# A change to a kernel

A Trainium2 kernel in raw Bass. Each change is traced through the code before it is run; then its result is given, and at the end why.

## The inputs

From the reference program:

~~~python
D_MODEL = 4096
BATCH = 1
SEQ = 256
DEPTH = 1
D_MIX = D_MODEL
W_CONV = D_MIX // 2
CONV_GROUPS = 16
CONV_K = 3
N_HEADS = 16
HEAD_DIM = (D_MIX - W_CONV) // N_HEADS
N_KV = 4
GQA = N_HEADS // N_KV
W_ATT = N_HEADS * HEAD_DIM
W_KV = N_KV * HEAD_DIM
L_CMP = 32
D_CMP = 16
L_SLC = 64
N_SEL = 16
N_LOCAL = 2
WIN = 512
Q_BLOCK = 128
SEL_Q_CHUNK = 32
N_BRANCH = 3
DEEPNORM_ALPHA = (2 * DEPTH) ** 0.25
DEEPNORM_BETA = (8 * DEPTH) ** -0.25
LN_EPS = 1e-5
NEG = -1e30
BIG = 1e9
SPLIT_SIZES = (W_CONV, W_CONV, W_CONV, W_CONV,
               W_ATT,
               W_KV, W_KV, W_KV, W_KV, W_KV, W_KV,
               W_ATT,
               N_HEADS * N_BRANCH)
N_IN = sum(SPLIT_SIZES)
kernel_name = "hymba_conv_nsa_deepnorm"
_drawn_inputs = setup_inputs
def setup_inputs(seed: int = 0) -> dict:
    key = jax.random.key(seed)
    ks = jax.random.split(key, 12)
    f32 = jnp.float32
    def nrm(k, shape, s):
        return jax.random.normal(k, shape, f32) * s
    return {
        "x": nrm(ks[0], (BATCH, SEQ, D_MODEL), 1.0),
        "w_in": nrm(ks[1], (DEPTH, D_MODEL, N_IN), D_MODEL ** -0.5),
        "conv_w": nrm(ks[2], (DEPTH, CONV_K, W_CONV), CONV_K ** -0.5),
        "cmp_pos_k": nrm(ks[3], (DEPTH, L_CMP, HEAD_DIM), 0.2),
        "cmp_w1_k": nrm(ks[4], (DEPTH, L_CMP * HEAD_DIM, HEAD_DIM), (L_CMP * HEAD_DIM) ** -0.5),
        "cmp_w2_k": nrm(ks[5], (DEPTH, HEAD_DIM, HEAD_DIM), HEAD_DIM ** -0.5),
        "cmp_pos_v": nrm(ks[6], (DEPTH, L_CMP, HEAD_DIM), 0.2),
        "cmp_w1_v": nrm(ks[7], (DEPTH, L_CMP * HEAD_DIM, HEAD_DIM), (L_CMP * HEAD_DIM) ** -0.5),
        "cmp_w2_v": nrm(ks[8], (DEPTH, HEAD_DIM, HEAD_DIM), HEAD_DIM ** -0.5),
        "w_out": nrm(ks[9], (DEPTH, D_MIX, D_MODEL), D_MIX ** -0.5 * DEEPNORM_BETA),
        "ln_g": 1.0 + nrm(ks[10], (DEPTH, D_MODEL), 0.02),
        "ln_b": nrm(ks[11], (DEPTH, D_MODEL), 0.02),
    }
def setup_inputs(seed=0):
    import zlib
    import numpy as np
    out = dict(_drawn_inputs(seed))
    spreads = {}
    factors = {'cmp_pos_k': 8.0,
     'cmp_w1_k': 5.151,
     'cmp_w2_k': 5.103,
     'cmp_pos_v': 5.001,
     'ln_g': 2.853,
     'ln_b': 2.87}
    for name, (base, spread) in spreads.items():
        noise = np.random.default_rng([zlib.crc32(name.encode()), seed]).standard_normal(out[name].shape)
        drawn = base * np.exp(spread * noise) if base else spread * noise
        out[name] = __import__('jax').numpy.asarray(drawn.astype(out[name].dtype))
    for name, factor in factors.items():
        out[name] = (out[name] * factor).astype(out[name].dtype)
    return out
~~~

## The kernel

This version passes the check below. Parts that the changes do not touch are left out, as marked.

~~~python
from contextlib import ExitStack
import numpy as np
import concourse.bass as bass
from concourse import mybir
F32 = mybir.dt.float32
F32R = mybir.dt.float32r
BF16 = mybir.dt.bfloat16
ALU = mybir.AluOpType
ACT = mybir.ActivationFunctionType
AX = mybir.AxisListType
P = 128
D = 4096
T = 256
TT = T // P
KT = D // P
W = 512
WC = 2048
HD = 128
NKV = 4
GQA = 4
WKV = NKV * HD
LC, DC = 32, 16
NC = T // DC - LC // DC + 1
SCALE = float(HD) ** -0.5
ALPHA = 2.0 ** 0.25
EPS = 1e-5
NEG = -1e30
C_H, C_BG, C_CG, C_ZC, C_Q = (WC * i for i in range(5))
C_KCMP = 5 * WC
C_VCMP = C_KCMP + WKV
C_KV = C_VCMP + WKV
C_ZA = C_KV + 4 * WKV
C_GATE = C_ZA + WC
NG = 48
GK = 2
GC = KT // GK
RING = 4
AHEAD = RING - 1
MLP_K = GC + 10
GATE0 = 2 * GC + 4
MLP_V = GATE0 + 3
PRO = GATE0 + 8
XP = 8
CH = 7
TURN = CH * GC
OUT0 = PRO + NKV * TURN
NOUT = D // W
LAST = OUT0 + NOUT * GC
assert TURN % RING == 0 and GC % RING == 0
ZA, KV, Q, H, CG, ZC, BG = range(CH)
PAIR = (1, 0, 1, 0, 1, 0, 2)
I_CMP, I_S, I_T, I_V, PERIOD = 54, 56, 60, 63, 10
I_U = CH * GC - 14
COLS = {ZA: C_ZA, Q: C_Q, H: C_H, CG: C_CG, ZC: C_ZC, BG: C_BG}
FW = 1024
FIN = T // P * D // FW
FIN_T = FIN // TT
FIN_POOL = (0, 1, 2, 5)
FIN_DVE = tuple(i for i in range(FIN) if i not in FIN_POOL)
class Signal:
    def __init__(self, sem, per=0, before=0):
        self.sem, self.per, self.before = sem, per, before
    def at(self, g, k):
        return g * self.per + (self.before + k)
def chunk_done(g, c):
    return g * TURN + (PRO + GC * (c + 1))
def landed_at(n, g=0, per=TURN):
    first, twice = PRO + KV * GC, GC // RING
    if n >= OUT0:
        extra, again = NKV * twice, 0
    else:
        extra, again = min(max((n - first) // RING + 1, 0), twice), twice
    return g * (16 * (per // RING + again)) + 16 * (n // RING + 1 + extra)
def over_keys(m):
    return m[:, :, :].rearrange("p r (t a) -> p (r t) a", a=1).to_broadcast([P, GQA * TT, NC])
def build(nc, x, w_in, conv_w, pos_k, w1_k, w2_k, pos_v, w1_v, w2_v, w_out, ln_g, ln_b, out):
# ... lines 77 to 79 left out
    with ExitStack() as ctx:
        top = [(nc.sbuf_base + 31) // 32 * 32]
        def region(kib):
            at = top[0]
            top[0] += int(kib * 1024)
            return at
        def place(name, shape, dt, at):
            return nc.alloc_sbuf_tensor_at(name, shape, dt, offset=at)
        def own(name, shape, dt):
            size = int(np.prod(shape[1:])) * (2 if dt == BF16 else 4)
            return place(name, shape, dt, region((size + 31) // 32 * 32 / 1024))
        r_x = region(64)
        xt_hi = place("xt_hi", [P, KT, T], F32R, r_x)
        xt_lo = place("xt_lo", [P, KT, T], F32R, r_x + 32 * 1024)
        y = place("y", [P, TT, D], F32, r_x)
        gamma = place("gamma", [P, D], F32, r_x + 32 * 1024)
        beta = place("beta", [P, D], F32, r_x + 48 * 1024)
        r_m = region(64)
        mix_hi = place("mix_hi", [P, KT, T], F32R, r_m)
        mix_lo = place("mix_lo", [P, KT, T], F32R, r_m + 32 * 1024)
        x_tok = place("x_tok", [P, TT, D], F32, r_m)
        a_tok = place("a_tok", [P, 2, 2, TT, W], F32, r_m)
        a_t = place("a_t", [P, 2, 2, 2, NKV, T], F32R, r_m + 32 * 1024)
# ... lines 103 to 105 left out
        r_s = top[0]
# ... lines 107 to 150 left out
        x_res = [place(f"x_res{i}", [P, TT, W], F32, r_s + 4096 * i) for i in range(2)]
        stats = place("stats", [P, TT, NOUT, 6], F32, r_s + 8192)
        mv = place("mv", [P, TT, 2], F32, r_s + 9 * 1024)
        eps = place("eps", [P, 1], F32, r_s + 9 * 1024 + 64)
        std = place("std", [P, TT], F32, r_s + 9 * 1024 + 128)
        rstd = place("rstd", [P, TT], F32, r_s + 9 * 1024 + 192)
        shift = place("shift", [P, TT], F32, r_s + 9 * 1024 + 256)
        bank = [ctx.enter_context(nc.psum_tensor(f"bank{i}", [P, W], F32)) for i in range(8)]
        def sem(name):
            return ctx.enter_context(nc.semaphore(name))
        landed = [sem(f"landed{i}") for i in range(RING)]
        s_hi = sem("s_hi")
        s_lo = sem("s_lo")
        s_used = sem("s_used")
# ... lines 165 to 213 left out
        res_in = [sem(f"res_in{i}") for i in range(2)]
        norm_in = sem("norm_in")
        y_sum = sem("y_sum")
        y_stat = sem("y_stat")
        out_tile0 = sem("out_tile0")
        mv_in, std_in = sem("mv_in"), sem("std_in")
        rstd_in, shift_in = sem("rstd_in"), sem("shift_in")
        n_scaled, n_gamma = sem("n_scaled"), sem("n_gamma")
        n_out_v, n_out_p = sem("n_out_v"), sem("n_out_p")
        stored = sem("stored")
        small = 16 * (1 + 2 * (P // DC + 1))
        block = ctx.enter_context(nc.Block())
        def as_f32(ap):
            return ap.bitcast(F32)
        def a_block(i, part, b):
            h, g0 = b // 2, b % 2 * 2
            src = bank[4 + b][:, :].rearrange("p (g t) -> p g t", g=2)
            return a_t[:, i, h, part, g0:g0 + 2, 0:T - h * DC], src[:, :, h * DC:T]
        @block.sync
        def _(sp):
            def load(slot, src, shape):
                k, c = shape
                dst = raw[slot][:, 0:k * c].rearrange("p (k c) -> p k c", k=k)
                sp.dma_start(dst, src).then_inc(landed[slot], 16)
            def rows(w, r0, n, c0, width):
                return w[bass.ds(r0, n * P), bass.ds(c0, width)].rearrange("(k p) c -> p k c", p=P)
            def first_loads(n):
# ... lines 241 to 258 left out
            for n in range(RING, PRO):
                sp.wait_ge(s_lo, n - AHEAD)
                first_loads(n)
            with sp.Fori(0, NKV) as g:
                for c in range(CH):
                    with sp.Fori(0, GC // RING) as j:
                        for k in range(RING):
                            n = PRO + c * GC + k
                            sp.wait_ge(s_lo, g * TURN + j * RING + (n - AHEAD))
                            r0 = j * (RING * GK * P) + k * GK * P
                            if c == KV:
# ... lines 270 to 278 left out
            with sp.Fori(0, NOUT) as c:
                for half in range(2):
                    with sp.Fori(0, GC // RING // 2) as j:
                        for k in range(RING):
                            n = OUT0 + half * GC // 2 + k
                            sp.wait_ge(s_lo, c * GC + j * RING + (n - AHEAD))
                            r0 = j * (RING * GK * P) + ((1 - half) * WC + k * GK * P)
                            load(n % RING, rows(w_out, r0, GK, c * W, W), (GK, W))
            for i in range(FIN):
                t, c0 = divmod(i * FW, D)
                if i in FIN_POOL:
                    sp.wait_ge(n_out_p, FIN_POOL.index(i) + 1)
                else:
                    sp.wait_ge(n_out_v, FIN_DVE.index(i) + 1)
                sp.dma_start(out[t * P:(t + 1) * P, c0:c0 + FW], y[:, t, c0:c0 + FW]).then_inc(stored, 16)
            sp.wait_ge(stored, 16 * FIN)
        @block.gpsimd
        def _(pool):
            pool.memset(ident[:, :], 0.0).then_inc(s_pool, 1)
            pool.memset(causal[:, :], 0.0).then_inc(s_pool, 1)
            pool.memset(c_neg[:, :, :], 0.0).then_inc(s_pool, 1)
            pool.memset(c_ok[:, :, :], 1.0).then_inc(s_pool, 1)
            pool.memset(fold[:, :], 0.0).then_inc(s_pool, 1)
            pool.wait_ge(s_pool, 5)
            pool.affine_select(out=ident[:, :], in_=ident[:, :], compare_op=ALU.not_equal, fill=1.0,
                               base=0, pattern=[[-1, P]], channel_multiplier=1).then_inc(s_const, 1)
            pool.affine_select(out=causal[:, :], in_=causal[:, :], compare_op=ALU.is_ge, fill=NEG,
                               base=0, pattern=[[-1, P]], channel_multiplier=1).then_inc(s_const, 1)
            for m, fill in ((c_neg, NEG), (c_ok, 0.0)):
                pool.affine_select(out=m[:, :, :], in_=m[:, :, :], compare_op=ALU.is_ge, fill=fill,
                                   base=-(LC - 1), pattern=[[P, TT], [-DC, NC]],
                                   channel_multiplier=1).then_inc(s_const, 1)
            pool.wait_ge(s_const, 4)
            pool.tensor_copy(ident_b[:, :], ident[:, :]).then_inc(s_const, 1)
            for i in range(2):
                for a in range(P // DC):
                    pool.dma_start(pos_sb[a * DC:(a + 1) * DC, i],
                                   pos[i].rearrange("(h b) d -> b h d", h=2)).then_inc(s_small, 16)
                pool.dma_start(w2_sb[:, i], w2[i]).then_inc(s_small, 16)
            pool.dma_start(conv_rows[:, :], conv_w.rearrange("k (b c) -> (k b) c", c=P)
                           ).then_inc(s_small, 16)
            for i in range(2):
                for part in range(2):
                    pool.memset(as_f32(a_t[:, i, 1, part, :, T - DC:T]), 0.0).then_inc(a_pad, 1)
            for half in range(2):
                pool.wait_ge(s_const, 5 + half)
                pool.affine_select(out=fold[:, :], in_=fold[:, :], compare_op=ALU.not_equal, fill=1.0,
                                   base=-half * (P // 2), pattern=[[-1, P // 2]], channel_multiplier=1
                                   ).then_inc(s_const, 1)
            pool.wait_ge(kc_in, 1)
            pool.wait_ge(vc_in, 1)
            pool.wait_ge(gates_in, 1)
            pool.wait_ge(taps_in, 1)
            with pool.Fori(0, NKV) as g:
                pool.wait_ge(cv.sem, cv.at(g, 0))
                for dst, src in ((kc_g[:, :], kc[:, bass.ds(g, 1), :]),
                                 (vc_g[0:NC, :], vc[0:NC, bass.ds(g, 1), :])):
                    pool.tensor_copy(dst, src.rearrange("p a n -> p (a n)")).then_inc(group_in.sem, 1)
                pool.tensor_copy(taps_g[:, :, :], taps[:, :, bass.ds(g * 4, 4)]).then_inc(group_in.sem, 1)
                pool.tensor_copy(gates_g[:, :, :], gates[:, :, bass.ds(g * (3 * GQA), 3 * GQA)]
                                 ).then_inc(group_in.sem, 1)
            pool.wait_ge(s_used, OUT0)
            for dst, src in ((gamma, ln_g), (beta, ln_b)):
                pool.dma_start(dst[:, :], src.to_broadcast([P, D])).then_inc(norm_in, 16)
            with pool.Fori(0, NOUT // 2) as c2:
                for b in range(2):
                    pool.wait_ge(y_sum, c2 * 4 + (2 * b + 2))
                    pool.dma_start(x_res[b][:, :, :],
                                   x[:, bass.ds(c2 * (2 * W) + b * W, W)].rearrange(
                                       "(t p) c -> p t c", p=P)).then_inc(res_in[b], 16)
            for i in FIN_POOL:
                t, c0 = divmod(i * FW, D)
                pool.wait_ge(n_gamma, i + 1)
                v = y[:, t, c0:c0 + FW]
                pool.tensor_tensor(v, v, beta[:, c0:c0 + FW], ALU.add).then_inc(n_out_p, 1)
        @block.scalar
        def _(act):
            def split(n, g=0, per=TURN):
                s = n % RING
                act.wait_ge(landed[s], landed_at(n, g, per))
                if n >= RING:
                    act.wait_ge(s_used, g * per + (n - AHEAD))
                act.activation(w_hi[s][:, :], raw[s][:, :], ACT.Copy).then_inc(s_hi, 1)
            def x_high(q):
                for b in range(2):
                    act.wait_ge(xt_ps, 2 * q + b + 1)
                    k = 4 * q + 2 * b
                    act.activation(xt_hi[:, k:k + 2, :], bank[4 + q % 2 * 2 + b][:, :].rearrange(
                        "p (k t) -> p k t", k=2), ACT.Copy).then_inc(xt_h, 1)
            def a_high(i):
                for b in range(4):
                    act.wait_ge(a_ps, 4 * i + b + 1)
                    dst, src = a_block(i, 0, b)
                    act.activation(dst, src, ACT.Copy).then_inc(a_h, 1)
            x_high(0)
            for n in range(AHEAD):
                split(n)
            for i in range(PRO):
# ... lines 377 to 386 left out
                split(i + AHEAD)
            act.wait_ge(s_used, PRO)
            act.activation(gate_t[:, :], bank[0][:, 0:T], ACT.Copy).then_inc(gate_t_in, 1)
            act.wait_ge(hid_ps, 2)
            act.activation(hid[:, 1].rearrange("p g n -> p (g n)"), bank[3][:, 0:64],
# ... lines 392 to 395 left out
            def evacuate(dst, func, c, g, done):
                act.wait_ge(s_used, chunk_done(g, c))
                for t in range(TT):
                    act.activation(dst[:, t, :], bank[2 * PAIR[c] + t][:, :], func
                                   ).then_inc(done.sem, 1)
            with act.Fori(0, NKV) as g:
                for i in range(TURN):
# ... lines 403 to 417 left out
                    if i == GC * (Q + 1) + 3:
                        act.wait_ge(q_ps.sem, q_ps.at(g, 1))
                        act.activation(q_t[:, 0:2, :], bank[6][:, :].rearrange("p (r t) -> p r t", r=2),
                                       ACT.Copy).then_inc(q_in.sem, 1)
                    if i == I_CMP + 1:
                        act.wait_ge(sc_v.sem, sc_v.at(g, 3))
                        act.activation(ec[:, :, :, :], sc[:, :, :, :], ACT.Exp, scale=SCALE
                                       ).then_inc(ec_in.sem, 1)
                    for r in range(GQA):
# ... lines 427 to 436 left out
                        if i == I_T + PERIOD * r:
                            act.wait_ge(p_ps.sem, p_ps.at(g, 2 * r + 1))
                            act.activation(p_t0[:, :, 0:P], bank[6][:, 0:2 * P].rearrange(
                                "p (b q) -> p b q", b=2), ACT.Copy).then_inc(pt_a.sem, 1)
                            act.activation(pc_t[0:NC, :], bank[6][0:NC, 2 * P:4 * P], ACT.Copy
                                           ).then_inc(pt_a.sem, 1)
                        if i == I_V + PERIOD * r:
                            act.wait_ge(o_in.sem, o_in.at(g, r + 1))
                            act.activation(mix_hi[:, bass.ds(g * 4 + r, 1), :].rearrange("p a t -> p (a t)"),
                                           att[:, :], ACT.Copy).then_inc(o_hi.sem, 1)
                    if i == GC * (H + 1):
                        evacuate(tok_a, ACT.Copy, H, g, h_tok)
# ... lines 449 to 451 left out
            for i in range(GC):
                if i == 3:
                    for b in range(2):
                        act.wait_ge(y_in.sem, y_in.at(NKV, b + 1))
                        act.activation(mix_hi[:, KT - 4 + 2 * b:KT - 2 + 2 * b, :],
                                       conv[:, 2 * b:2 * b + 2, :], ACT.Copy).then_inc(y_hi.sem, 1)
                split(OUT0 + i + AHEAD)
            with act.Fori(1, NOUT - 1) as c:
                for i in range(GC):
                    split(OUT0 + i + AHEAD, c, GC)
            for i in range(GC - AHEAD):
                split(OUT0 + (NOUT - 1) * GC + i + AHEAD)
            def deviation(t):
                act.wait_ge(mv_in, t + 1)
                act.activation(std[:, t:t + 1], mv[:, t, 1:2], ACT.Sqrt, bias=eps[:, :]).then_inc(std_in, 1)
            deviation(0)
            for i in range(FIN):
                if i == FIN_T:
                    deviation(1)
                t, c0 = divmod(i * FW, D)
                v = y[:, t, c0:c0 + FW]
                act.wait_ge(shift_in, t + 1)
                act.activation(v, v, ACT.Identity, scale=rstd[:, t:t + 1], bias=shift[:, t:t + 1]
                               ).then_inc(n_scaled, 1)
        @block.vector
        def _(dve):
            def split(n, g=0, per=TURN, width=GK * W):
                s = n % RING
                dve.wait_ge(s_hi, g * per + (n + 1))
                dve.tensor_tensor(w_lo[s][:, 0:width], raw[s][:, 0:width], as_f32(w_hi[s][:, 0:width]),
                                  ALU.subtract).then_inc(s_lo, 1)
            def low(dst, src, high, done):
                dve.tensor_tensor(dst, src, as_f32(high), ALU.subtract).then_inc(done, 1)
            def x_low(q):
                for b in range(2):
                    dve.wait_ge(xt_h, 2 * q + b + 1)
                    k = 4 * q + 2 * b
                    low(xt_lo[:, k:k + 2, :], bank[4 + q % 2 * 2 + b][:, :].rearrange(
                        "p (k t) -> p k t", k=2), xt_hi[:, k:k + 2, :], xt_l)
            def a_low(i):
                for b in range(4):
                    dve.wait_ge(a_h, 4 * i + b + 1)
                    dst, src = a_block(i, 1, b)
                    low(dst, src, a_block(i, 0, b)[0], a_l)
            def a_tokens(i):
                for t in range(TT):
                    dve.wait_ge(s_used, (GC, GATE0)[i])
                    for h in range(2):
                        last = dve.tensor_tensor(
                            a_tok[:, i, h, t, :].rearrange("p (g d) -> p g d", g=NKV),
                            bank[2 * i + t][:, :].rearrange("p (g d) -> p g d", g=NKV),
                            pos_sb[:, i, h:h + 1, :].to_broadcast([P, NKV, HD]), ALU.add)
                        last.then_inc(a_in, 1)
# ... lines 505 to 542 left out
            def gate(g):
                dve.wait_ge(s_used, chunk_done(g, -1))
                dve.wait_ge(zc_tok.sem, zc_tok.at(g, 0))
                for t in range(TT):
                    dve.tensor_tensor(tok_b[:, t, :], bank[4 + t][:, :], tok_b[:, t, :], ALU.mult
                                      ).then_inc(g_tok.sem, 1)
            def conv_out(g):
                dve.wait_ge(cv.sem, cv.at(g, 0))
                for b in range(2):
                    dve.wait_ge(g_ps.sem, g_ps.at(g, b + 1))
                    v = conv[:, 2 * b:2 * b + 2, :]
                    dve.tensor_tensor(v, bank[6 + b][:, :].rearrange("p (f t) -> p f t", f=2), v, ALU.mult
                                      ).then_inc(y_in.sem, 1)
            def conv_low(g, block0):
                for b in range(2):
                    dve.wait_ge(y_hi.sem, y_hi.at(g, b + 1))
                    at = bass.ds(block0 + 2 * b, 2)
                    low(mix_lo[:, at, :], conv[:, 2 * b:2 * b + 2, :], mix_hi[:, at, :], y_lo.sem)
            with dve.Fori(0, NKV) as g:
                for i in range(TURN):
# ... lines 563 to 653 left out
                    if i == I_U:
                        dve.wait_ge(group_in.sem, group_in.at(g, 4))
                        for tap in range(3):
                            for f in range(4):
# ... lines 658 to 660 left out
                                if tap == 0:
                                    dve.wait_ge(u_ps.sem, u_ps.at(g, f // 2 + 1))
                                    dve.tensor_scalar(c, u, w, None, ALU.mult).then_inc(cv.sem, 1)
                                else:
                                    dve.wait_ge(cv.sem, cv.at(g, 4 * tap + f - 3))
                                    dve.scalar_tensor_tensor(out=c, in0=u[:, 0:T - tap], scalar=w, in1=c,
                                                             op0=ALU.mult, op1=ALU.add).then_inc(cv.sem, 1)
                    split(PRO + i + AHEAD, g)
            def tile_sums(c, b, t):
                dve.scalar_tensor_tensor(out=y[:, t, bass.ds(c * W, W)], in0=x_res[b][:, t, :],
                                         scalar=ALPHA, in1=bank[2 * (1 - b) + t][:, :],
                                         op0=ALU.mult, op1=ALU.add).then_inc(y_sum, 1)
            def tile_stats(c, t, sums):
                dve.wait_ge(y_sum, sums)
                st = stats[:, t, bass.ds(c, 1), :].rearrange("p a s -> p (a s)")
                dve.bn_stats(st, y[:, t, bass.ds(c * W, W)]).then_inc(y_stat, 1)
            def chunk_sums(c, b, loads, done, before):
                dve.wait_ge(s_used, done)
                dve.wait_ge(res_in[b], loads)
                for t in range(TT):
                    tile_sums(c, b, t)
                for t in range(TT):
                    tile_stats(c, t, before + (t + 1))
            for i in range(GC):
# ... lines 685 to 687 left out
                    conv_out(NKV)
                if i == 4:
                    conv_low(NKV, KT - 4)
                    dve.wait_ge(y_lo.sem, y_lo.at(NKV, 2))
                    dve.memset(eps[:, :], EPS).then_inc(y_sum, 4)
                split(OUT0 + i + AHEAD)
            with dve.Fori(0, NOUT // 2 - 1) as c2:
                for b in range(2):
                    chunk_sums(c2 * 2 + b, b, c2 * 16 + 16, c2 * (2 * GC) + (OUT0 + (b + 1) * GC),
                               c2 * 4 + (4 + 2 * b))
                    for i in range(GC):
                        split(OUT0 + (b + 1) * GC + i + AHEAD, c2, 2 * GC)
            c = NOUT - 2
            chunk_sums(c, 0, c // 2 * 16 + 16, OUT0 + (c + 1) * GC, 4 + 2 * c)
            for i in range(GC - AHEAD):
                split(OUT0 + (NOUT - 1) * GC + i + AHEAD)
            def mean_var(t):
                tile_sums(NOUT - 1, 1, t)
                tile_stats(NOUT - 1, t, 4 + 2 * (NOUT - 1) + t + 1)
                dve.wait_ge(y_stat, 2 * NOUT - 1 + t)
                dve.bn_aggr(mv[:, t, :], stats[:, t, :, :].rearrange("p c s -> p (c s)")
                            ).then_inc(mv_in, 1)
            def scale_shift(t):
                dve.wait_ge(std_in, t + 1)
                dve.reciprocal(rstd[:, t:t + 1], std[:, t:t + 1]).then_inc(rstd_in, 1)
                dve.wait_ge(rstd_in, t + 1)
                dve.scalar_tensor_tensor(out=shift[:, t:t + 1], in0=mv[:, t, 0:1], scalar=-1.0,
                                         in1=rstd[:, t:t + 1], op0=ALU.mult, op1=ALU.mult
                                         ).then_inc(shift_in, 1)
            dve.wait_ge(out_tile0, 1)
            dve.wait_ge(res_in[1], NOUT // 2 * 16)
            mean_var(0)
            scale_shift(0)
            dve.wait_ge(norm_in, 32)
            for i in range(FIN):
                if i == FIN_T - 2:
                    dve.wait_ge(s_used, LAST)
                    mean_var(1)
                if i == FIN_T - 1:
                    scale_shift(1)
                t, c0 = divmod(i * FW, D)
                v = y[:, t, c0:c0 + FW]
                dve.wait_ge(n_scaled, i + 1)
                dve.tensor_tensor(v, v, gamma[:, c0:c0 + FW], ALU.mult).then_inc(n_gamma, 1)
                if i in FIN_DVE:
                    dve.wait_ge(n_gamma, i + 1)
                    dve.tensor_tensor(v, v, beta[:, c0:c0 + FW], ALU.add).then_inc(n_out_v, 1)
        @block.tensor
        def _(pe):
            def granule(s, hi, lo, k0, pair, width, tiles, first, last, tokens=range(TT)):
                for k in range(tiles):
                    wh = w_hi[s][:, k * width:(k + 1) * width]
                    wl = w_lo[s][:, k * width:(k + 1) * width]
                    for t in tokens:
                        xh, xl = (m[:, k0 + k, t * P:(t + 1) * P] for m in (hi, lo))
                        acc = bank[2 * pair + t][:, 0:width]
                        pe.matmul(acc, xh, wl, start=first and k == 0, stop=False)
                        pe.matmul(acc, xh, wh, start=False, stop=False)
                        mm = pe.matmul(acc, xl, wh, start=False, stop=last and k == tiles - 1)
                return mm
            def transpose(dst, src):
                rows = src.shape[0]
                return pe.transpose(dst, src, ident[0:rows, 0:rows])
            def x_transposes(q):
                pe.wait_ge(x_in[q], 16)
                for b in range(2):
                    if q >= 2:
                        pe.wait_ge(xt_l, 2 * (q - 2) + b + 1)
                    for k in range(2):
                        kt = 4 * q + 2 * b + k
                        for t in range(TT):
                            last = transpose(bank[4 + q % 2 * 2 + b][:, k * T + t * P:k * T + (t + 1) * P],
                                             x_tok[:, t, kt * P:(kt + 1) * P])
                    last.then_inc(xt_ps, 1)
# ... lines 762 to 775 left out
            def chunk_granules(base, g, per, hi, lo, pair, steps):
                for j in range(GC):
                    steps(j)
                    n = base + j
                    if base == GC and n >= MLP_K:
                        n += 4
                    pe.wait_ge(s_lo, g * per + (n + 1))
                    granule(n % RING, hi, lo, GK * j, pair, W, GK, j == 0, j == GC - 1).then_inc(s_used, 1)
            pe.wait_ge(s_const, 5)
            x_transposes(0)
            def chunk0_steps(j):
                if j < GC - 2 and j % 2 == 0:
                    x_transposes(j // 2 + 1)
                pe.wait_ge(xt_l, j + 1)
            def mlp(i, j, acc):
                n = (MLP_K, MLP_V)[i] + j
                pe.wait_ge(s_lo, n + 1)
                pe.wait_ge(a_l, 4 * i + 4)
                for k in range(8):
                    h, at = divmod(8 * j + k, DC)
                    tokens = a_t[:, i, h].rearrange("p l g t -> p l (g t)")[:, :, at:NKV * T:DC]
                    mm = pe.matmul(acc.rearrange("p (l e) -> p l e", l=2), tokens,
                                   parts[n % RING][:, :, k * HD:(k + 1) * HD],
                                   start=j == 0 and k == 0, stop=j == 3 and k == 7)
                mm.then_inc(s_used, 1)
            def sum_parts(i, acc):
                pe.wait_ge(hid_4_in, i + 1)
                pe.matmul(acc, hid_4[:, i, 0, :], fold[:, :], start=True, stop=False)
                pe.matmul(acc, hid_4[:, i, 1, :], fold[:, :], start=False, stop=True).then_inc(hid_ps, 1)
# ... lines 805 to 823 left out
            def gate_granule(n):
                pe.wait_ge(s_lo, n + 1)
                j = n - GATE0 - (4 if n >= MLP_V else 0)
                for k in range(8):
                    wh, wl = (m[n % RING][:, k * P:(k + 1) * P] for m in (w_hi, w_lo))
                    xh, xl = (m[:, 8 * j + k, :] for m in (xt_hi, xt_lo))
                    acc = bank[0][:, 0:T]
                    pe.matmul(acc, wh, xl, start=j == 0 and k == 0, stop=False)
                    pe.matmul(acc, wh, xh, start=False, stop=False)
                    mm = pe.matmul(acc, wl, xh, start=False, stop=j == 3 and k == 7)
                mm.then_inc(s_used, 1)
# ... lines 835 to 853 left out
            def gate_transposes(g):
                pe.wait_ge(cv.sem, cv.at(g, 0))
                pe.wait_ge(g_tok.sem, g_tok.at(g, 2))
                for b in range(2):
                    for f in range(2):
                        for t in range(TT):
                            last = transpose(bank[6 + b][:, f * T + t * P:f * T + (t + 1) * P],
                                             tok_b[:, t, (2 * b + f) * P:(2 * b + f + 1) * P])
                    last.then_inc(g_ps.sem, 1)
            def heads_transposes(done):
                for b in range(2):
                    for f in range(2):
                        for t in range(TT):
                            last = transpose(bank[6 + b][:, f * T + t * P:f * T + (t + 1) * P],
                                             tok_a[:, t, (2 * b + f) * P:(2 * b + f + 1) * P])
                    last.then_inc(done.sem, 1)
            def group_steps(g, i):
# ... lines 871 to 899 left out
                for r in range(GQA):
# ... lines 901 to 930 left out
                    if i == I_V + PERIOD * r:
# ... lines 932 to 935 left out
                        for b in range(2):
                            v = tok_b[:, :, (2 * b + 1) * P:(2 * b + 2) * P]
                            pe.matmul(acc, v[:, 0, :], p_t0[:, b, :], start=False, stop=False)
                            mm = pe.matmul(acc[:, P:T], v[:, 1, :], p_t1[:, b, :], start=False, stop=b == 1)
                        mm.then_inc(o_ps.sem, 1)
                if i == GC * ZC:
                    pe.wait_ge(h_tok.sem, h_tok.at(g, 2))
# ... lines 943 to 951 left out
            def first_steps(j):
                if j == 0:
                    pe.wait_ge(zc_tok.sem, zc_tok.at(NKV, 0))
                if j == 3:
                    gate_transposes(NKV)
                if j == 14:
                    pe.wait_ge(y_lo.sem, y_lo.at(NKV, 2))
            def no_steps(j):
                pass
            chunk_granules(OUT0, 0, 2 * GC, mix_hi, mix_lo, 1, first_steps)
            chunk_granules(OUT0 + GC, 0, 2 * GC, mix_hi, mix_lo, 0, no_steps)
            with pe.Fori(1, NOUT // 2 - 1) as c2:
                for b in range(2):
                    pe.wait_ge(y_sum, c2 * 4 + (2 * b + 2))
                    chunk_granules(OUT0 + b * GC, c2, 2 * GC, mix_hi, mix_lo, 1 - b, no_steps)
            pe.wait_ge(y_sum, 2 * NOUT - 2)
            chunk_granules(LAST - 2 * GC, 0, 0, mix_hi, mix_lo, 1, no_steps)
            pe.wait_ge(y_sum, 2 * NOUT)
            for j in range(GC - RING):
                n = LAST - GC + j
                pe.wait_ge(s_lo, n + 1)
                granule(n % RING, mix_hi, mix_lo, GK * j, 0, W, GK, j == 0, False).then_inc(s_used, 1)
            for t in range(TT):
                for j in range(GC - RING, GC):
                    n = LAST - GC + j
                    if t == 0:
                        pe.wait_ge(s_lo, n + 1)
                    mm = granule(n % RING, mix_hi, mix_lo, GK * j, 0, W, GK, False, j == GC - 1, (t,))
                    if t == 1:
                        mm.then_inc(s_used, 1)
                    elif j == GC - 1:
                        mm.then_inc(out_tile0, 1)
NAMES = ["x", "w_in", "conv_w", "cmp_pos_k", "cmp_w1_k", "cmp_w2_k", "cmp_pos_v", "cmp_w1_v",
         "cmp_w2_v", "w_out", "ln_g", "ln_b"]
def kernel(**inputs):
    import concourse.bacc as bacc
    from concourse.bass_utils import run_bass_kernel_spmd as run
    nc = bacc.Bacc("TRN2", target_bir_lowering=False, num_devices=1, dynamic_dma_scratch_size=8192)
    arrays, args = {}, []
    for name in NAMES:
        a = np.ascontiguousarray(inputs[name])
        arrays[f"in_{name}"] = a
        args.append(nc.dram_tensor(f"in_{name}", a.shape, mybir.dt.from_np(a.dtype),
                                   kind="ExternalInput").ap())
    o = nc.dram_tensor("out_y", (1, T, D), F32, kind="ExternalOutput").ap()
    build(nc, *args, o)
    return run(nc, [arrays], core_ids=[0]).results[0]["out_y"]
~~~

## The check

Each version is built for the chip and then run in the instruction-level simulator with its race detector on. The run must end, and the outputs must be finite and agree with the reference within bounds. A version can fail by a data race, a semaphore race, a deadlock, NaN or inf, wrong values, a read of memory that it has not written, or a refusal by the build. The simulator fills memory that was never written with NaN and refuses most reads of bytes that still belong to an earlier tile. The race detector takes semaphore waits and drains, with what follows from them, as order. Queue order serves between TensorE's matmuls and transposes, except in the row-tile case below; on another engine it does not order a compute instruction's write after an earlier compute instruction's read, whatever the distance. It also counts as data races, when nothing orders them, two engines on one PSUM bank and 32-partition quadrant, reads included; two matmuls from different row tiles of one tiling mode into one bank and quadrant; and two Pool instructions in which different Q7 cores both read or both write the same 16 partitions, the cores being counted from each operand's start partition. A wait on an engine's compute instruction covers its earlier compute instructions. Most reads of SBUF or PSUM bytes last written under another tensor's name are refused, padding included.

## Change 1, to the kernel above

~~~diff
--- before.py
+++ after.py
@@ -52,11 +52,16 @@
 I_CMP, I_S, I_T, I_V, PERIOD = 54, 56, 60, 63, 10
 I_U = CH * GC - 14
 COLS = {ZA: C_ZA, Q: C_Q, H: C_H, CG: C_CG, ZC: C_ZC, BG: C_BG}
-FW = 1024
-FIN = T // P * D // FW
-FIN_T = FIN // TT
-FIN_POOL = (0, 1, 2, 5)
-FIN_DVE = tuple(i for i in range(FIN) if i not in FIN_POOL)
+FIN = TT * NOUT
+FIN_P = (1, 4, 6)
+NP, NV = len(FIN_P), NOUT - len(FIN_P)
+FB = 6
+LOW = 32
+RA = LOW + 2
+def by_pool(i):
+    return i % NOUT in FIN_P
+def finished(i):
+    return sum(1 for k in range(i + 1) if by_pool(k) == by_pool(i))
 class Signal:
     def __init__(self, sem, per=0, before=0):
         self.sem, self.per, self.before = sem, per, before
@@ -93,7 +98,7 @@
         xt_lo = place("xt_lo", [P, KT, T], F32R, r_x + 32 * 1024)
         y = place("y", [P, TT, D], F32, r_x)
         gamma = place("gamma", [P, D], F32, r_x + 32 * 1024)
-        beta = place("beta", [P, D], F32, r_x + 48 * 1024)
+        affine = place("affine", [RA, D], F32R, r_x + 48 * 1024)
         r_m = region(64)
         mix_hi = place("mix_hi", [P, KT, T], F32R, r_m)
         mix_lo = place("mix_lo", [P, KT, T], F32R, r_m + 32 * 1024)
@@ -155,6 +160,10 @@
         std = place("std", [P, TT], F32, r_s + 9 * 1024 + 128)
         rstd = place("rstd", [P, TT], F32, r_s + 9 * 1024 + 192)
         shift = place("shift", [P, TT], F32, r_s + 9 * 1024 + 256)
+        terms = place("terms", [P, TT, RA], F32, r_s + 9 * 1024 + 320)
+        affine_raw = place("affine_raw", [RA, D // 2], F32, r_s + 10 * 1024)
+        offset = place("offset", [P, NP, W], F32, r_s + 18 * 1024)
+        terms_t = place("terms_t", [RA, TT, P], F32R, r_s + 24 * 1024)
         bank = [ctx.enter_context(nc.psum_tensor(f"bank{i}", [P, W], F32)) for i in range(8)]
         def sem(name):
             return ctx.enter_context(nc.semaphore(name))
@@ -218,7 +227,14 @@
         out_tile0 = sem("out_tile0")
         mv_in, std_in = sem("mv_in"), sem("std_in")
         rstd_in, shift_in = sem("rstd_in"), sem("shift_in")
-        n_scaled, n_gamma = sem("n_scaled"), sem("n_gamma")
+        affine_zero, affine_raw_in = sem("affine_zero"), sem("affine_raw_in")
+        affine_hi, affine_lo = sem("affine_hi"), sem("affine_lo")
+        y_gamma = sem("y_gamma")
+        terms_0 = sem("terms_0")
+        terms_in, terms_ps, terms_t_in = sem("terms_in"), sem("terms_ps"), sem("terms_t_in")
+        offset_ps = sem("offset_ps")
+        offset_in = sem("offset_in")
+        scaled = sem("scaled")
         n_out_v, n_out_p = sem("n_out_v"), sem("n_out_p")
         stored = sem("stored")
         small = 16 * (1 + 2 * (P // DC + 1))
@@ -285,12 +301,10 @@
                             r0 = j * (RING * GK * P) + ((1 - half) * WC + k * GK * P)
                             load(n % RING, rows(w_out, r0, GK, c * W, W), (GK, W))
             for i in range(FIN):
-                t, c0 = divmod(i * FW, D)
-                if i in FIN_POOL:
-                    sp.wait_ge(n_out_p, FIN_POOL.index(i) + 1)
-                else:
-                    sp.wait_ge(n_out_v, FIN_DVE.index(i) + 1)
-                sp.dma_start(out[t * P:(t + 1) * P, c0:c0 + FW], y[:, t, c0:c0 + FW]).then_inc(stored, 16)
+                t, c = divmod(i, NOUT)
+                sp.wait_ge(n_out_p if by_pool(i) else n_out_v, finished(i))
+                sp.dma_start(out[t * P:(t + 1) * P, c * W:(c + 1) * W], y[:, t, c * W:(c + 1) * W]
+                             ).then_inc(stored, 16)
             sp.wait_ge(stored, 16 * FIN)
         @block.gpsimd
         def _(pool):
@@ -338,19 +352,57 @@
                 pool.tensor_copy(gates_g[:, :, :], gates[:, :, bass.ds(g * (3 * GQA), 3 * GQA)]
                                  ).then_inc(group_in.sem, 1)
             pool.wait_ge(s_used, OUT0)
-            for dst, src in ((gamma, ln_g), (beta, ln_b)):
-                pool.dma_start(dst[:, :], src.to_broadcast([P, D])).then_inc(norm_in, 16)
-            with pool.Fori(0, NOUT // 2) as c2:
+            pool.dma_start(gamma[:, :], ln_g.to_broadcast([P, D])).then_inc(norm_in, 16)
+            def residual(c0, b):
+                pool.dma_start(x_res[b][:, :, :], x[:, bass.ds(c0, W)].rearrange("(t p) c -> p t c", p=P)
+                               ).then_inc(res_in[b], 16)
+            def times_gamma(c0, t):
+                v = y[:, t, bass.ds(c0, W)]
+                pool.tensor_tensor(v, v, gamma[:, bass.ds(c0, W)], ALU.mult).then_inc(y_gamma, 1)
+            def affine_rows(half):
+                cols = slice(half * D // 2, (half + 1) * D // 2)
+                for row, n, src in ((0, 2, ln_g), (2, 1, ln_b), (LOW, 1, ln_g), (LOW + 1, 1, ln_b)):
+                    pool.dma_start(affine_raw[row:row + n, :], src[:, cols].to_broadcast([n, D // 2])
+                                   ).then_inc(affine_raw_in, 16)
+            def affine_low(half):
+                v = affine[LOW:RA, half * D // 2:(half + 1) * D // 2]
+                pool.wait_ge(affine_hi, half + 1)
+                pool.tensor_tensor(v, affine_raw[LOW:RA, :], as_f32(v), ALU.subtract
+                                   ).then_inc(affine_lo, 1)
+            pool.wait_ge(y_sum, 4)
+            for b in range(2):
+                residual(b * W, b)
+            pool.memset(affine_raw[:, :], 0.0).then_inc(affine_zero, 1)
+            pool.memset(terms[:, :, :], 0.0).then_inc(affine_zero, 1)
+            pool.wait_ge(affine_zero, 2)
+            for row in (2, LOW + 1):
+                pool.memset(terms[:, :, row:row + 1], 1.0).then_inc(terms_0, 1)
+            affine_rows(0)
+            affine_low(0)
+            pool.wait_ge(affine_lo, 1)
+            affine_rows(1)
+            pool.wait_ge(norm_in, 16)
+            with pool.Fori(1, NOUT // 2) as c2:
                 for b in range(2):
                     pool.wait_ge(y_sum, c2 * 4 + (2 * b + 2))
-                    pool.dma_start(x_res[b][:, :, :],
-                                   x[:, bass.ds(c2 * (2 * W) + b * W, W)].rearrange(
-                                       "(t p) c -> p t c", p=P)).then_inc(res_in[b], 16)
-            for i in FIN_POOL:
-                t, c0 = divmod(i * FW, D)
-                pool.wait_ge(n_gamma, i + 1)
-                v = y[:, t, c0:c0 + FW]
-                pool.tensor_tensor(v, v, beta[:, c0:c0 + FW], ALU.add).then_inc(n_out_p, 1)
+                    residual(c2 * (2 * W) + b * W, b)
+                    pool.wait_ge(y_stat, c2 * 4 + (2 * b - 2))
+                    for t in range(TT):
+                        times_gamma(c2 * (2 * W) + (b - 2) * W, t)
+            affine_low(1)
+            for c in range(NOUT - 2, NOUT - 1):
+                pool.wait_ge(y_stat, 2 * c + 2)
+                for t in range(TT):
+                    times_gamma(c * W, t)
+            for t in range(TT):
+                pool.wait_ge(y_stat, 2 * NOUT - 1 + t)
+                times_gamma((NOUT - 1) * W, t)
+                for k in range(NP):
+                    n = t * NP + k + 1
+                    pool.wait_ge(scaled, n)
+                    pool.wait_ge(offset_in, n)
+                    v = y[:, t, FIN_P[k] * W:(FIN_P[k] + 1) * W]
+                    pool.tensor_tensor(v, v, offset[:, k, :], ALU.add).then_inc(n_out_p, 1)
         @block.scalar
         def _(act):
             def split(n, g=0, per=TURN):
@@ -456,23 +508,36 @@
                         act.activation(mix_hi[:, KT - 4 + 2 * b:KT - 2 + 2 * b, :],
                                        conv[:, 2 * b:2 * b + 2, :], ACT.Copy).then_inc(y_hi.sem, 1)
                 split(OUT0 + i + AHEAD)
+            def affine_high(half):
+                act.wait_ge(affine_raw_in, 64 * (half + 1))
+                act.activation(affine[:, half * D // 2:(half + 1) * D // 2], affine_raw[:, :], ACT.Copy
+                               ).then_inc(affine_hi, 1)
+            affine_high(0)
             with act.Fori(1, NOUT - 1) as c:
                 for i in range(GC):
                     split(OUT0 + i + AHEAD, c, GC)
+            affine_high(1)
             for i in range(GC - AHEAD):
                 split(OUT0 + (NOUT - 1) * GC + i + AHEAD)
             def deviation(t):
                 act.wait_ge(mv_in, t + 1)
                 act.activation(std[:, t:t + 1], mv[:, t, 1:2], ACT.Sqrt, bias=eps[:, :]).then_inc(std_in, 1)
-            deviation(0)
-            for i in range(FIN):
-                if i == FIN_T:
-                    deviation(1)
-                t, c0 = divmod(i * FW, D)
-                v = y[:, t, c0:c0 + FW]
-                act.wait_ge(shift_in, t + 1)
-                act.activation(v, v, ACT.Identity, scale=rstd[:, t:t + 1], bias=shift[:, t:t + 1]
-                               ).then_inc(n_scaled, 1)
+            for t in range(TT):
+                deviation(t)
+                act.wait_ge(terms_ps, t + 1)
+                act.activation(terms_t[:, t, :], bank[0][0:RA, 0:P], ACT.Copy).then_inc(terms_t_in, 1)
+                for k in range(NP):
+                    i = t * NOUT + FIN_P[k]
+                    v = y[:, t, FIN_P[k] * W:(FIN_P[k] + 1) * W]
+                    if k == 0:
+                        act.wait_ge(y_gamma, 2 * NOUT - 2)
+                        act.wait_ge(rstd_in, t + 1)
+                    act.activation(v, v, ACT.Copy, scale=rstd[:, t:t + 1]).then_inc(scaled, 1)
+                    act.wait_ge(offset_ps, i + 1)
+                    if t:
+                        act.wait_ge(n_out_p, (t - 1) * NP + k + 1)
+                    act.activation(offset[:, k, :], bank[2 + i % FB][:, :], ACT.Copy
+                                   ).then_inc(offset_in, 1)
         @block.vector
         def _(dve):
             def split(n, g=0, per=TURN, width=GK * W):
@@ -711,27 +776,34 @@
                 dve.wait_ge(std_in, t + 1)
                 dve.reciprocal(rstd[:, t:t + 1], std[:, t:t + 1]).then_inc(rstd_in, 1)
                 dve.wait_ge(rstd_in, t + 1)
-                dve.scalar_tensor_tensor(out=shift[:, t:t + 1], in0=mv[:, t, 0:1], scalar=-1.0,
-                                         in1=rstd[:, t:t + 1], op0=ALU.mult, op1=ALU.mult
-                                         ).then_inc(shift_in, 1)
+                for dst, n in ((shift[:, t:t + 1], 1), (terms[:, t, 0:RA:LOW].bitcast(F32R), 2)):
+                    dve.scalar_tensor_tensor(out=dst, in0=mv[:, t, 0:1].to_broadcast([P, n]), scalar=-1.0,
+                                             in1=rstd[:, t:t + 1].to_broadcast([P, n]),
+                                             op0=ALU.mult, op1=ALU.mult).then_inc(shift_in, 1)
+                dve.wait_ge(shift_in, 2 * t + 2)
+                dve.tensor_tensor(terms[:, t, 1:2], shift[:, t:t + 1], terms[:, t, 0:1], ALU.subtract
+                                  ).then_inc(terms_in, 1)
+            def finish(i):
+                t, c = divmod(i, NOUT)
+                v = y[:, t, c * W:(c + 1) * W]
+                dve.wait_ge(y_gamma, 2 * NOUT - 2 if c < NOUT - 1 else 2 * NOUT - 1 + t)
+                dve.wait_ge(offset_ps, i + 1)
+                dve.scalar_tensor_tensor(out=v, in0=v, scalar=rstd[:, t:t + 1], in1=bank[2 + i % FB][:, :],
+                                         op0=ALU.mult, op1=ALU.add).then_inc(n_out_v, 1)
+            dve.wait_ge(terms_0, 2)
             dve.wait_ge(out_tile0, 1)
             dve.wait_ge(res_in[1], NOUT // 2 * 16)
             mean_var(0)
             scale_shift(0)
-            dve.wait_ge(norm_in, 32)
-            for i in range(FIN):
-                if i == FIN_T - 2:
-                    dve.wait_ge(s_used, LAST)
-                    mean_var(1)
-                if i == FIN_T - 1:
-                    scale_shift(1)
-                t, c0 = divmod(i * FW, D)
-                v = y[:, t, c0:c0 + FW]
-                dve.wait_ge(n_scaled, i + 1)
-                dve.tensor_tensor(v, v, gamma[:, c0:c0 + FW], ALU.mult).then_inc(n_gamma, 1)
-                if i in FIN_DVE:
-                    dve.wait_ge(n_gamma, i + 1)
-                    dve.tensor_tensor(v, v, beta[:, c0:c0 + FW], ALU.add).then_inc(n_out_v, 1)
+            rest = [i for i in range(FIN) if not by_pool(i)]
+            for i in rest[:NV - 1]:
+                finish(i)
+            dve.wait_ge(s_used, LAST)
+            mean_var(1)
+            finish(rest[NV - 1])
+            scale_shift(1)
+            for i in rest[NV:]:
+                finish(i)
         @block.tensor
         def _(pe):
             def granule(s, hi, lo, k0, pair, width, tiles, first, last, tokens=range(TT)):
@@ -971,16 +1043,40 @@
                 n = LAST - GC + j
                 pe.wait_ge(s_lo, n + 1)
                 granule(n % RING, mix_hi, mix_lo, GK * j, 0, W, GK, j == 0, False).then_inc(s_used, 1)
-            for t in range(TT):
-                for j in range(GC - RING, GC):
-                    n = LAST - GC + j
-                    if t == 0:
-                        pe.wait_ge(s_lo, n + 1)
-                    mm = granule(n % RING, mix_hi, mix_lo, GK * j, 0, W, GK, False, j == GC - 1, (t,))
-                    if t == 1:
-                        mm.then_inc(s_used, 1)
-                    elif j == GC - 1:
-                        mm.then_inc(out_tile0, 1)
+            def last_granule(j, t):
+                return granule((LAST - GC + j) % RING, mix_hi, mix_lo, GK * j, 0, W, GK, False,
+                               j == GC - 1, (t,))
+            def terms_transpose(t):
+                pe.wait_ge(terms_in, t + 1)
+                if t:
+                    pe.wait_ge(terms_t_in, t)
+                transpose(bank[0][0:RA, 0:P], terms[:, t, :]).then_inc(terms_ps, 1)
+            def offsets(blocks):
+                for i in blocks:
+                    t, c = divmod(i, NOUT)
+                    if i >= FB:
+                        if by_pool(i - FB):
+                            pe.wait_ge(offset_in, finished(i - FB))
+                        else:
+                            pe.wait_ge(n_out_v, finished(i - FB))
+                    pe.matmul(bank[2 + i % FB][:, :], terms_t[:, t, :], affine[:, c * W:(c + 1) * W],
+                              start=True, stop=True).then_inc(offset_ps, 1)
+            for j in range(GC - RING, GC):
+                pe.wait_ge(s_lo, LAST - GC + j + 1)
+                mm = last_granule(j, 0)
+            mm.then_inc(out_tile0, 1)
+            for j in range(GC - RING, GC):
+                if j == GC - 2:
+                    terms_transpose(0)
+                if j == GC - 1:
+                    pe.wait_ge(terms_t_in, 1)
+                    pe.wait_ge(affine_lo, 2)
+                    offsets(range(FB))
+                last_granule(j, 1).then_inc(s_used, 1)
+            offsets(range(FB, NOUT))
+            terms_transpose(1)
+            pe.wait_ge(terms_t_in, 2)
+            offsets(range(NOUT, FIN))
 NAMES = ["x", "w_in", "conv_w", "cmp_pos_k", "cmp_w1_k", "cmp_w2_k", "cmp_pos_v", "cmp_w1_v",
          "cmp_w2_v", "w_out", "ln_g", "ln_b"]
 def kernel(**inputs):
~~~

### Trace

1. Hunks in order.
- Constants: FIN=16, FIN_P=(1,4,6), NP=3, NV=5, FB=6, LOW=32, RA=34.
- `beta` becomes `affine` [34,4096] F32R at r_x+48K.
- New `terms`, `affine_raw`, `offset`, `terms_t` in r_s.
- New semaphores; `n_scaled`, `n_gamma` removed.
- SP: 16 stores of 512 columns.
- Pool: residual loop from c2=1, memsets, affine rows, `times_gamma`, offset adds.
- ACT: `affine_high`, `terms_t` copy from bank0, scale, `offset` copy from banks 2..6.
- DVE: `terms` writes, `finish`.
- PE: `terms_transpose` into bank0, `offsets` into banks 2..7.

2. Layout, from r_s. `shift` ends at 9480. `terms` runs 9536..9808 (2·34·4=272). `affine_raw` runs 10240..18432, `offset` 18432..24576, `terms_t` 24576..25600. No new name overlaps another. The size of r_s and its earlier tenants (lines 107 to 150) are left out. Pool's first write follows `pool.wait_ge(y_sum, 4)`, the increment on the `eps` memset that follows `y_lo.at(NKV, 2)`. `affine` lies over `xt_lo`, whose readers end at `s_used` OUT0; ACT writes it after `affine_raw_in` 64, whose DMAs follow `pool.wait_ge(s_used, OUT0)`.

3. Semaphore count. About ten net new semaphores; the printed ones plus about fifty left-out lines stay below the 256 on the core, of which some are reserved.

4. Pool memsets and partitions. `affine_raw` and `terms` are zeroed, then `wait_ge(affine_zero, 2)`. Two memsets write `terms[:, :, 2:3]` and `[:, :, 33:34]`, start partition 0, so the same core serves the same partitions, and the bytes are disjoint. The two zero memsets both start at partition 0 as well. `affine_low` works on partitions 32..33; counted from its start partition, core 0 serves partitions that core 2 serves in a start-0 instruction. Question: is it ordered against neighbours? `affine_low(0)`: before it the terms memsets (write partitions 32..47 by core 2), with no Pool wait on `terms_0`. It waits `affine_hi` 1, which follows `affine_raw_in` 64, DMAs issued by Pool after those memsets but not waiting on their completion. So `memset(terms[..., 33:34])` and `affine_low(0)` are two Pool writes to partitions 32..47 with different cores by that counting, and no wait links them. The bytes differ (`terms` against `affine`); the stated rule speaks of the same 16 partitions, not of bytes. This stays open as a possible race.

5. `affine_low(1)`. Before it, `times_gamma` in the loop reads and writes all 128 partitions from start 0; Pool never waits on `y_gamma`. Loop end may or may not drain; that is builder behaviour. After it, `times_gamma(6·W, t)` waits only `y_stat` 14, not `affine_lo` 2. So a start-32 instruction and a start-0 instruction both read and write partitions 32..33 unordered. If the rule needs overlapping bytes, these are disjoint tensors and it closes; if not, it is a race.

6. `affine_raw` reuse. Second-half DMAs follow `pool.wait_ge(affine_lo, 1)`, which follows `affine_hi` 1, so both readers are done. `affine_raw_in`: 64 needs all four DMAs; 128 all eight; the second four are issued after the wait for 64 was met. Clean.

7. Liveness of the affine chain. ACT `affine_high(0)` sits after splits up to OUT0+GC+2; Pool needs only `y_sum` 4 first, given by DVE at i=4. `affine_high(1)` follows the ACT loop, which needs PE progress, which needs `y_sum`, which needs residual loads from Pool; Pool issues `affine_rows(1)` before its loop. Pool loop: c2=1,b=0 waits `y_sum` 6 and `y_stat` 2 (chunk 0), gamma on chunk 0; c2=3,b=1 waits `y_sum` 16, `y_stat` 12, loads chunk 7, gamma on chunk 5. No cycle. `y_gamma` reaches 14 after chunk 6, 15 and 16 for chunk 7.

8. bank0 in the tail. Chunk 7 accumulates t=0 in bank0, t=1 in bank1. `terms_transpose(0)` waits `terms_in` 1, which follows `mean_var(0)` whose `tile_sums` read bank0. Ordered. ACT reads bank0 after `terms_ps`; `terms_transpose(1)` waits `terms_t_in` 1. DVE does not touch bank0 again. The `start=True` clears only its own bank, per the Trainium skill, "PSUM — Partial Sum Buffer", so bank1's open group survives.

9. Banks 2..7. Chunk 6's sums read banks 2,3 on DVE before `terms_in`; a wait on that later instruction covers them. Blocks 0..5 use banks 2..7; block 6 (bank 2) waits `n_out_v` finished(0)=1; block 7 (bank 3) waits `offset_in` finished(1)=1; block 12 (bank 2) follows block 6, pool, finished(6)=3; block 15 follows block 9, finished=4. Each bank has one reader engine. Row tiles: the offset matmul has K=34, the earlier granule matmuls K=128 into banks 2,3, ordered through `y_sum` and `terms_in` in any case.

10. Liveness in the tail. rest=[0,2,3,5,7,...]. DVE finishes 0,2,3,5 (offset_ps ≤6, `y_gamma` 14), waits LAST, `mean_var(1)`, then `finish(7)` needs `y_gamma` 15 and `offset_ps` 8. Pool t=0: `y_stat` 15, gamma, then k=0..2 needing `offset_in` 3, i.e. `offset_ps` 7: block 6 needs `n_out_v` 1, met. `y_gamma` 14 needs `affine_low(1)` passed, met. ACT `deviation(1)` follows its t=0 work. Blocks 8..15 wait on finished counts 2,3,2,4,3,5,6(v for block 8),4: block 14 waits `n_out_v` finished(8)=6, given by `finish(8)` needing `offset_ps` 9. No cycle.

11. `y` ordering. ACT scales chunks 1,4,6 after `y_gamma` 14; all gamma writes for c≤6, both t, are inside 14. Pool adds after `scaled` and `offset_in`. `offset[:, k]` rewrite waits `n_out_p`. `mean_var(1)` reads `stats` only plus chunk 7. `times_gamma` follows `y_stat`. `terms` is read at `terms[:, t, 0:1]` after `shift_in` 2t+2, and after `terms_0` 2.

12. Values. terms: col0=sh, col1=s−sh, col2=1, col32=sh, col33=1. affine rows: 0,1 γhi, 2 βhi, 32 γlo, 33 βlo, rest zero. Sum ≈ sγ+β, added to rstd·y·γ. Correct. Rows 3..31 are zeroed in both operands, so no NaN.

13. Legality. The start partition 32 for Pool is quadrant-aligned, and both inputs start at 32. `ACT.Copy` with a pointer scale, a Pool write of F32R, a strided F32R bitcast write and an F32R matmul with K=34: the Trainium skill does not forbid these in stated terms; a refusal remains possible, chiefly Copy with an AP scale or the transpose of a tile partly written as F32R.

14. Weighing. Counts, banks, values and liveness close. Remaining: the Pool core rule in steps 4 and 5. The check counts two Pool instructions whose different cores both read or both write the same 16 partitions, counted from start partition; `affine_low` at partition 32 beside start-0 `times_gamma` and memsets, with no `affine_lo` 2 or `terms_0` wait on Pool, fits that wording on every schedule. The Trainium skill, "GPSIMD Engine Reference", states consecutive Pool instructions are no barrier between cores. A data race is forecast, with a pass and a build refusal as the alternatives.

Verdict before the run: it fails with a data race (chance of passing: 36 in 100).

### Result

The version failed with a data race.

~~~text
RaceCondition: Serialization hazard (Pool instruction with Q7 core 2 writing SBUF partitions 32-47 then Pool instruction with Q7 core 0 writing SBUF partitions 32-47): the earlier instruction is Pool instruction #63 and engine Pool is only synchronized with Pool instructions through #61 when the current instruction issues; two Q7 cores both reading, or both writing, the same 16 SBUF partitions at the same time can corrupt data and hang the Pool engine (seen on trn2 hardware). Make the Pool engine wait for the earlier instruction's completion before it issues the current one.
Earlier instruction:
I-996 :  PL Memset out=[dt.float32@terms_117_set+33:[[68, 128], [34, 2]]] mode=Const constant=1065353216  update:S[terms_0]++1
Current instruction:
I-1002 :  PL TensorTensor wait:S[affine_hi]>=1 out=[dt.float32r@affine_53_set+131072:[[4096, 2], [1, 2048]]] in=[dt.float32@affine_raw_118_set+65536:[[2048, 2], [1, 2048]], dt.float32@affine_53_set+131072:[[4096, 2], [1, 2048]]] op=AluOpType.subtract  update:S[affine_lo]++1
~~~

## Trying a fix

Step 4 found it: #63 is the memset of `terms` column 33, core 2 on partitions 32-47; the current instruction is `affine_low(0)`, core 0 there; `affine_zero` 2 covers only #61. Pool must wait for `terms_0` 2. Step 5's two gaps around `affine_low(1)` need waits too.

~~~diff
--- before.py
+++ after.py
@@ -379,4 +379,5 @@
                 pool.memset(terms[:, :, row:row + 1], 1.0).then_inc(terms_0, 1)
             affine_rows(0)
+            pool.wait_ge(terms_0, 2)
             affine_low(0)
             pool.wait_ge(affine_lo, 1)
@@ -390,5 +391,7 @@
                     for t in range(TT):
                         times_gamma(c2 * (2 * W) + (b - 2) * W, t)
+            pool.wait_ge(y_gamma, 2 * (NOUT - 2))
             affine_low(1)
+            pool.wait_ge(affine_lo, 2)
             for c in range(NOUT - 2, NOUT - 1):
                 pool.wait_ge(y_stat, 2 * c + 2)
~~~

Both column memsets end before `affine_low(0)`. The loop gives 3·2·2 = 12 `y_gamma` increments, so the second wait is met by Pool's own earlier work; `affine_lo` 2 then closes the far side. No wait depends on later Pool work, so no cycle arises. Remaining risks are the left-out tenants of r_s under the new tensors and the accuracy of the float32r offset matmul. Chance of passing: 77 in 100.

The patched version passed the check.

The run confirms that the patched version passes the check; it was not run on a chip. The `terms_0` wait cures the reported pair. The waits on `y_gamma` and `affine_lo` 2 close step 5's gaps by the same rule, but no run tested them alone. The change stays whole. Given up is the overlap between Q7 cores at these points; no further place shows in the printed lines.

## Why change 1 failed

The deciding rule comes from the message: two Pool instructions in which different Q7 cores both read, or both write, the same 16 partitions need a completion wait or an explicit drain between them, even where the tensors are disjoint, as `terms` and `affine` are. Before the change, every Pool compute operand started at partition 0, so each core kept its own partitions. The message says that such a pair can corrupt data and hang Pool on trn2.

The trace in hindsight. Step 4 decided it. The result settles the question it left open: disjoint bytes do not close the hazard.

Step 9 is false in "Each bank has one reader engine": bank 2 is read by DVE for block 0 and by ACT for blocks 6 and 12; the waits in `offsets` order them.

Step 5's pair, `affine_low(1)` beside `times_gamma`, was not reached in the failing run; the patched version orders it on both sides. Step 13's doubt about refusal is settled: the build accepted the kernel. Steps 2 and 3 rested on left-out lines.

To carry over. When a change makes the operands of Pool compute instructions start at different partitions, count the Q7 cores from each operand's start partition. Where different cores both read, or both write, the same 16 partitions in two instructions, check that Pool waits for the earlier one's completion before it issues the later one, even where the tensors differ.
